# A change to a kernel

A Trainium2 kernel in Tile. Each change is traced through the code before it is run; then its result is given, and at the end why.

## The inputs

From the reference program:

~~~python
D_MODEL = 1024
BATCH = 1
SEQ = 512
DEPTH = 2
HEAD_DIM = 64
N_HEADS_TOTAL = D_MODEL // HEAD_DIM
A_Q_HEADS = N_HEADS_TOTAL // 4
A_KV_HEADS = max(1, A_Q_HEADS // 2)
B_HEADS = (N_HEADS_TOTAL - A_Q_HEADS) // 2
C_HEADS = N_HEADS_TOTAL - A_Q_HEADS - B_HEADS
A_Q_W = A_Q_HEADS * HEAD_DIM
A_KV_W = A_KV_HEADS * HEAD_DIM
B_W = B_HEADS * HEAD_DIM
C_W = C_HEADS * HEAD_DIM
MIX_W = A_Q_W + B_W + C_W
IN_COLS = A_Q_W + 2 * A_KV_W + 3 * B_W + 3 * C_W
GRID_W = 64
AXIAL_THETA = 10000.0
NA_ROWS_MAX = 8
NA_COLS = 16
C_BRANCHES = ((128, 1), (512, 4), (2048, 16))
ROPE_THETA = 500000.0
ROPE_DIMS = HEAD_DIM // 4
Q_BLOCK = 128
N_EXPERTS = 16
EC_CAPACITY = 2
D_FF_EXPERT = 1024
D_PLE = 256
EPS = 1e-6
NEG_INF = -1e30
kernel_name = "hybrid_parallel_heads_ec_moe_encoder"
_drawn_inputs = setup_inputs
def setup_inputs(seed: int = 0) -> dict:
    key = jax.random.key(seed)
    ks = jax.random.split(key, 20)
    f32 = jnp.float32
    nrm = lambda k, shape, sc: jax.random.normal(k, shape, f32) * sc
    gain = lambda k, shape: 1.0 + 0.05 * jax.random.normal(k, shape, f32)
    return {
        "x": nrm(ks[0], (BATCH, SEQ, D_MODEL), 1.0),
        "p": nrm(ks[1], (DEPTH, BATCH, SEQ, D_PLE), 1.0),
        "g_mix": gain(ks[2], (DEPTH, D_MODEL)),
        "w_in": nrm(ks[3], (DEPTH, D_MODEL, IN_COLS), D_MODEL ** -0.5),
        "qk_gain": gain(ks[4], (DEPTH, 3, 2, HEAD_DIM)),
        "na_bias": nrm(ks[5], (DEPTH, B_HEADS, 2 * NA_ROWS_MAX - 1, 2 * NA_COLS - 1), 0.1),
        "g_out": gain(ks[6], (DEPTH, MIX_W)),
        "w_out": nrm(ks[7], (DEPTH, MIX_W, D_MODEL), MIX_W ** -0.5),
        "g_ffn": gain(ks[8], (DEPTH, D_MODEL)),
        "w_router": nrm(ks[9], (DEPTH, D_MODEL, N_EXPERTS), D_MODEL ** -0.5),
        "w_gate": nrm(ks[10], (DEPTH, N_EXPERTS, D_MODEL, D_FF_EXPERT), D_MODEL ** -0.5),
        "w_up": nrm(ks[11], (DEPTH, N_EXPERTS, D_MODEL, D_FF_EXPERT), D_MODEL ** -0.5),
        "w_down": nrm(ks[12], (DEPTH, N_EXPERTS, D_FF_EXPERT, D_MODEL), D_FF_EXPERT ** -0.5),
        "g_ple": gain(ks[13], (DEPTH, D_MODEL)),
        "w_ple_gate": nrm(ks[14], (DEPTH, D_MODEL, D_MODEL), D_MODEL ** -0.5),
        "w_ple_proj": nrm(ks[15], (DEPTH, D_PLE, D_MODEL), D_PLE ** -0.5),
    }
def setup_inputs(seed=0):
    import zlib
    import numpy as np
    out = dict(_drawn_inputs(seed))
    spreads = {}
    factors = {'g_ple': 6.114}
    for name, (base, spread) in spreads.items():
        noise = np.random.default_rng([zlib.crc32(name.encode()), seed]).standard_normal(out[name].shape)
        drawn = base * np.exp(spread * noise) if base else spread * noise
        out[name] = __import__('jax').numpy.asarray(drawn.astype(out[name].dtype))
    for name, factor in factors.items():
        out[name] = (out[name] * factor).astype(out[name].dtype)
    return out
~~~

## The kernel

This version passes the check below. Parts that the changes do not touch are left out, as marked.

~~~python
from contextlib import ExitStack
import ml_dtypes
import numpy as np
import concourse.bass as bass
import concourse.tile as tile
from concourse import mybir
from concourse._compat import with_exitstack
from concourse.masks import make_identity
BF16 = mybir.dt.bfloat16
F32 = mybir.dt.float32
F32R = mybir.dt.float32r
U32 = mybir.dt.uint32
AF = mybir.ActivationFunctionType
ALU = mybir.AluOpType
AX = mybir.AxisListType
PSUM = bass.MemoryType.PSUM
DRAM = bass.MemoryType.DRAM
D = 1024
SEQ = 512
DEPTH = 2
IN_COLS = 2816
NE = 16
FF = 1024
DP = 256
EPS = 1e-6
BPAD = 16
NABIAS = 6 * 15 * 31
NEG = -1e30
SLOT = 2048
NSLOT = 18
IN_BLOCKS = (("cq", 1664, 384), ("ck", 2048, 384), ("cv", 2432, 384), ("a", 0, 512), ("bq", 512, 384),
             ("bk", 896, 384), ("bv", 1280, 384))
SET_EXP, SET_SILU, SET_SIG = "natural_log_exp_and_others", "silu_and_others", "sigmoid_and_others"
PACE = (1.0, 0.75, 0.8)
# ... lines 35 to 41 stand in the diff
    rows, cols = orig // 64, orig % 64
    def ang(pos, n, theta):
        inv = np.float32(theta) ** (-np.arange(0, n, 2, dtype=np.float32) / np.float32(n))
        return pos.astype(np.float32)[:, None] * inv[None, :].astype(np.float32)
    ar, ac, a1 = ang(rows, 32, 10000.0), ang(cols, 32, 10000.0), ang(orig, 16, 500000.0)
    cosa = np.concatenate([np.cos(ar), np.cos(ar), np.cos(ac), np.cos(ac)], 1)
    sina = np.concatenate([-np.sin(ar), np.sin(ar), -np.sin(ac), np.sin(ac)], 1)
    cosc = np.concatenate([np.cos(a1), np.cos(a1)], 1)
    sinc = np.concatenate([-np.sin(a1), np.sin(a1)], 1)
    def tiles(a):
        return a.astype(np.float32).reshape(4, 128, -1).transpose(1, 0, 2).reshape(128, -1)
    rope = np.concatenate([tiles(cosa), tiles(sina), tiles(cosc), tiles(sinc)], 1)
    dd = np.abs(orig[:, None] - orig[None, :])
    n = ((dd <= 64).astype(int) + ((dd % 4 == 0) & (dd <= 256)) + (dd % 16 == 0))
    logn = np.where(n > 0, np.log(np.maximum(n, 1)), NEG)
    maskb = []
    for i, kc0 in ((0, 0), (1, 8), (3, 32)):
        c = 16 * i + np.arange(128) // 8
        kc = kc0 + np.arange(256) // 8
        cs = np.clip(c - 8, 0, 48)
        ok = (kc[None, :] >= cs[:, None]) & (kc[None, :] < cs[:, None] + 16)
        maskb.append(np.where(ok, 0.0, NEG))
    p, f, t = np.arange(128)[:, None], np.arange(128)[None, :], np.arange(7)[None, :, None] - 3
    before = (f % 8 < p % 8)[:, None, :] | ((f % 8 == p % 8)[:, None, :] & (16 * t + (f // 8 - p // 8)[:, None, :] < 0))
# ... lines 66 to 69 left out
class Slots:
# ... lines 71 to 80 left out
    def want(self, key, loads):
        self.queue.append((key, loads))
# ... lines 83 to 116 left out
    def tile(self, i):
        self.free.remove(i)
        t = self.lent.get(i, self.pool).tile([128, SLOT], F32, tag=f"slot{i}", name=f"slot{i}", bufs=1)
        self.where[id(t)] = (i, t)
        return t
# ... lines 122 to 125 left out
    def give(self, *tiles):
        for t in tiles:
            self.free.append(self.where.pop(id(t))[0])
        self.pump()
class Side:
    def __init__(self):
        self.queue = []
        self.credit = 0.0
        self.pace = 1.0
    def start(self, items, pace):
        self.queue.extend(items)
        self.pace = pace
        self.credit = 0.0
    def step(self, cost):
        if not self.queue:
            return
        self.credit += cost * self.pace
        while self.queue and self.credit > 0:
            c, f = self.queue.pop(0)
            f()
            self.credit -= c
    def drain(self):
        while self.queue:
            self.queue.pop(0)[1]()
@with_exitstack
def trunk(ctx: ExitStack, tc: tile.TileContext, x, p, w_in, qk_gain, na_bias, w_out,
# ... lines 152 to 158 stand in the diff
    h = pool.tile([128, 4, D], F32, name="h")
    slots = Slots(nc, pool)
    side = Side()
    class Phase:
        def __init__(self, name, side="left"):
            self.cm = tc.tile_pool(name=name, bufs=1, side=side, reuse_waits="tile")
            self.pool = self.cm.__enter__()
        def tile(self, n, tag, bufs=1, p=128):
            return self.pool.tile([p, n], F32, tag=tag, name=tag, bufs=bufs)
        def close(self):
            self.cm.__exit__(None, None, None)
    bk = [pps.tile([128, 512], F32, name=f"bank{i}") for i in range(8)]
    MAIN, FREE = (0, 1, 2, 3), (4, 5, 6, 7)
    PAIRS = ((0, 1), (2, 3), (4, 5), (6, 7))
    def rows_ap(ap, i, c0=0, n=D):
        return bass.AP(tensor=ap.tensor, offset=ap.offset + 16 * i * D + c0,
                       ap=[[D, 16], [64 * D, 8], [1, n]])
    def plan(l):
        for name, c0, w in IN_BLOCKS:
            for hf in range(2):
                slots.want((l, name, hf),
                           [(lambda t, w=w: t[:, 0:4 * w].rearrange("q (k c) -> q k c", k=4),
                             w_in[l, 512 * hf:512 * hf + 512, c0:c0 + w].rearrange("(k q) c -> q k c", q=128))])
# ... lines 182 to 189 left out
        mat(("out",), w_out[l], (2, 3))
        slots.want((l, "out", 0),
                   [(lambda t, s=s: t[64 * s:64 * s + 64, :].rearrange("q (k f) -> q k f", k=2),
                     w_out[l, 128 * s:128 * s + 128, :].rearrange("(k q) f -> q k f", q=64)) for s in range(2)])
        mat(("out",), w_out[l], (1,))
        for e in range(0, NE, 2):
            if e == 2 * EMBED:
                chunks(("pp",), w_ple_proj[l])
            for name, w in (("g", w_gate), ("u", w_up), ("d", w_down)):
                for i in range(4):
                    for j in range(2):
                        slots.want((l, name, e + j, i), [(lambda t: t, w[l, e + j, i])])
        chunks(("ple",), w_ple_gate[l])
    ph = Phase("init")
    vrow = ph.tile(128, "vrow", p=64)
    S.dma_start(out=vrow, in_=gains)
    for l in range(depth):
        plan(l)
    nc.sync.dma_start(out=h[:, 0, :], in_=rows_ap(x, 0))
    slots.keep(NSLOT - 1)
    for t in range(1, 4):
        nc.sync.dma_start(out=h[:, t, :], in_=rows_ap(x, t))
    ident = pool.tile([128, 128], F32, name="ident")
# ... lines 213 to 219 stand in the diff
    st = pool.tile([128, 60], F32, name="st")
    def rsqrt(dst, ms, a, b):
        S.activation(a, ms, AF.Ln)
        S.activation(a, a, AF.Exp, scale=-0.5)
        V.scalar_tensor_tensor(b, a, -0.5, a, ALU.mult, ALU.mult)
        V.tensor_mul(b, b, ms)
        V.scalar_tensor_tensor(dst, b, 1.5, a, ALU.add, ALU.mult)
    ss4, ms4, ta4, tb4 = (st[:, 4 * i:4 * i + 4] for i in range(4))
    rtok = st[:, 16:20]
    rtok2 = st[:, 20:24]
    lsm = [st[:, 24 + 4 * i:28 + 4 * i] for i in range(3)]
    tokf = st[:, 36:44]
    gatec = st[:, 44:52]
    rslot = st[:, 52:60]
    def unused(n):
        return ph.pool.tile([128, D], BF16, tag="unused", name="unused", bufs=1)[:, 0:n]
    def square_sum(t):
        S.activation(unused(D), h[:, t, :], AF.Square, accum_out=ss4[:, t:t + 1])
    def rstd_chain():
        V.tensor_scalar(ms4, ss4, 1.0 / D, EPS, ALU.mult, ALU.add)
        rsqrt(rtok, ms4, ta4, tb4)
    live = [0]
    def split(src, n, c=None):
        if c is None:
            live[0] += 1
            c = ph.tile(1024, "ch", 4)
        hi, lo = c[:, 0:n], c[:, 512:512 + n]
        S.copy(hi.bitcast(F32R), src)
        G.tensor_tensor(lo.bitcast(F32R), src, hi, ALU.subtract)
        return hi.bitcast(F32R), lo.bitcast(F32R)
    def evac_split(hi, lo, b, g):
        S.activation(hi.bitcast(F32R), b, AF.Copy, scale=g)
        V.scalar_tensor_tensor(lo.bitcast(F32R), b, g, hi, ALU.mult, ALU.subtract)
    def four(t):
        return t.rearrange("q (j s) -> q j s", j=4)
    def tile_T(t, banks, hi, lo=None, g=None):
        for f in range(2):
# ... lines 257 to 263 stand in the diff
            if lo is None:
                if f == 0:
                    S.copy(four(hi[f])[:, :, c], four(b))
                else:
                    V.tensor_copy(four(hi[f])[:, :, c], four(b))
            else:
                for j in range(4):
                    evac_split(four(hi[f])[:, j, c], four(lo[f])[:, j, c], b[:, 128 * j:128 * j + 128], g(4 * f + j))
    class Project:
        def __init__(self, banks, n, lhs, wsrc, ks=range(8), lead=0, tail=2, pre=None, fin=None, used=None):
            self.banks, self.n, self.lhs, self.wsrc = banks, n, lhs, wsrc
            self.pre, self.fin, self.used = pre, fin, used
            self.ks = list(ks)
            nk = len(self.ks)
            tail = min(tail, nk)
            self.lead = lead
            self.order = [(i, t) for t in range(4) for i in range(lead)]
            self.order += [(i, t) for i in range(lead, nk - tail) for t in range(4)]
            self.order += [(i, t) for t in range(4) for i in range(nk - tail, nk)]
            self.parts = []
            self.given = 0
            self.begun = 0
        def give(self, parts):
            self.parts.extend(parts)
            self.given = len(parts)
        def ensure(self, upto):
            while len(self.parts) <= min(upto, len(self.ks) - 1) and live[0] < 4:
# ... lines 291 to 294 left out
                self.parts.append(split(src, self.n))
# ... lines 296 to 301 left out
        def run(self, at=None, nxt=None):
            at = {i: list(v) for i, v in (at or {}).items()}
# ... lines 304 to 309 left out
            for i, t in self.order:
                if i > begun:
                    self.ensure(i + 2)
                    begun = i
                    for f in at.pop(i, []):
# ... lines 315 to 319 left out
                b = bk[self.banks[t]][:, 0:self.n]
                a = self.lhs(0, k)[:, 128 * t:128 * t + 128].bitcast(F32R)
                c = self.lhs(1, k)[:, 128 * t:128 * t + 128].bitcast(F32R)
                mm(b, a, wh, start=seen[t] == 0, stop=False)
                mm(b, a, wl, start=False, stop=False)
                mm(b, c, wh, start=False, stop=seen[t] == nk - 1)
# ... lines 326 to 334 left out
            for i in sorted(at):
                for f in at[i]:
# ... lines 337 to 374 left out
    ph, pa = Phase("mix"), Phase("attention", "right")
    slots.keep(NSLOT - 3)
    layer = Layer(0)
    for l in range(depth):
# ... lines 379 to 381 left out
        sa = ph.tile(368, "sa")
# ... lines 383 to 400 left out
        wr = ph.tile(256, "wr").rearrange("q (k e) -> q k e", k=8)
# ... lines 402 to 410 left out
        def fin_qk(t):
            raw[t] = pa.tile(384, "raw", 4)
            S.copy(raw[t], bk[MAIN[t]][:, 0:384])
        def post_qk(nq, nk, gq, mode, par, dst):
# ... lines 415 to 420 left out
            rows = dict(raw)
            def stat(t):
                sq = pa.tile(384, "w")
                S.activation(sq[:, 0:w], rows[t][:, 0:w], AF.Square)
                V.tensor_reduce(ss[:, t, :], heads(sq[:, 0:w]), axis=AX.X, op=ALU.add)
            def chain():
                V.tensor_tensor(msv, ss, rtok2[:, :, None].to_broadcast([128, 4, nh]), ALU.mult)
# ... lines 428 to 432 left out
                V.tensor_tensor(rq, tv, rtok[:, :, None].to_broadcast([128, 4, nh]), ALU.mult)
            def norm(t):
                y = heads(rows[t][:, 0:w])
                V.tensor_tensor(y, y, rq[:, t, :, None].to_broadcast([128, nh, 64]), ALU.mult)
                for a, b, g in ((0, nq, gq), (nq, nh, gq + 1)):
                    if b > a and not (mode == "b" and b == nq):
                        V.tensor_tensor(y[:, a:b], y[:, a:b], gain[:, g, None, :].to_broadcast([128, b - a, 64]),
                                        ALU.mult)
                if mode == "a":
                    z = heads(pa.tile(384, "w")[:, 0:w])
                    for hf in range(2):
                        zo = z.rearrange("q a (x f d) -> q a x f d", x=2, f=2)[:, :, :, hf, :]
                        yi = y.rearrange("q a (x f d) -> q a x f d", x=2, f=2)[:, :, :, 1 - hf, :]
                        sv = sina[:, t].rearrange("q (x f d) -> q x f d", x=2, f=2)[:, :, hf, :]
                        V.tensor_tensor(zo, yi, sv[:, None].to_broadcast([128, nh, 2, 16]), ALU.mult)
                    V.tensor_tensor(y, y, cosa[:, t, None, :].to_broadcast([128, nh, 64]), ALU.mult)
                    V.tensor_tensor(y, y, z, ALU.add)
                elif mode == "c":
                    z = pa.tile(384, "w")[:, 0:16 * nh].rearrange("q (a d) -> q a d", d=16)
                    for hf in range(2):
                        V.tensor_tensor(z[:, :, 8 * hf:8 * hf + 8], y[:, :, 8 - 8 * hf:16 - 8 * hf],
                                        sinc[:, t, None, 8 * hf:8 * hf + 8].to_broadcast([128, nh, 8]), ALU.mult)
                    V.tensor_tensor(y[:, :, 0:16], y[:, :, 0:16],
                                    cosc[:, t, None, :].to_broadcast([128, nh, 16]), ALU.mult)
                    V.tensor_tensor(y[:, :, 0:16], y[:, :, 0:16], z, ALU.add)
# ... lines 458 to 464 stand in the diff
                else:
                    V.tensor_copy(d, four(b)[:, 0:nh // 2, :])
            return {0: [lambda: stat(0), lambda: stat(1)], 1: [lambda: stat(2), lambda: stat(3), chain],
                    2: [lambda: norm(0)], 3: [lambda: norm(1)], 4: [lambda: tr(0), lambda: norm(2)],
                    5: [lambda: tr(1), lambda: norm(3)], 6: [lambda: tr(2)], 7: [lambda: tr(3)]}
        def fin_v(c0, dst):
            n = dst.shape[2]
            return lambda t: S.activation(dst[:, t, :], bk[MAIN[t]][:, c0:c0 + n], AF.Copy, scale=rtok[:, t:t + 1])
        def stats_h():
            stats()
            V.tensor_tensor(rtok2, rtok, rtok, ALU.mult)
        def gains_h():
            tc.keep_in_program_order(V.tensor_tensor(gain[:, 3], gain[:, 2], gain[:, 3], ALU.mult))
            tc.keep_in_program_order(G.tensor_tensor(wr[:, :, 0:16], wr[:, :, 0:16], gcols[:, 2, l, :, None].to_broadcast([128, 8, 16]), ALU.mult))
        groups = {"c": (640, 384, 0), "a": (0, 256, 1), "b": (256, 384, 2)}
        mt, mts, og = {}, [], {}
        class Attention:
            SB = (4, 5)
            def __init__(self, kind, pairs, ptb):
                self.kind, self.pairs, self.ptb = kind, pairs, ptb
                self.units = []
                for pi in range(len(pairs)):
                    for hf in range(2):
                        for q in ((0,) if kind == "b" else (0, 1)):
                            for s in range(2):
                                self.units.append((2 * pi + hf, s, q))
                self.pw, self.ow = {}, {}
            def qk(self, n):
                hp, _, q = self.units[n]
                pr = self.pairs[hp // 2]
# ... lines 495 to 498 left out
                for t, k0, o, w in spans:
                    for s in range(2):
                        r = slice(64 * s, 64 * s + 64)
                        mm(bk[self.SB[s]][:, o:o + w], pr["q"][r, 128 * t:128 * t + 128], pr["k"][r, k0:k0 + w],
                           start=True, stop=True)
            def soft(self, n):
                hp, s, q = self.units[n]
                b = bk[self.SB[n % 2]]
                pp = self.pw[n] = pa.tile(512, "p", 3)
                parts = 2 if self.kind == "b" else 1
                i0 = parts * n % 32
                for i in range(parts):
                    w = 512 // parts
                    nm, ls = negm[:, i0 + i:i0 + i + 1], lsum[:, i0 + i:i0 + i + 1]
                    pv, sv = pp[:, w * i:w * i + w], b[:, w * i:w * i + w]
                    if self.kind == "a":
                        V.tensor_reduce(nm, sv, axis=AX.X, op=ALU.max, negate=True)
                        S.activation(pv, sv, AF.Exp, bias=nm, accum_out=ls)
                        continue
                    if self.kind == "b":
                        t = 2 * (hp % 2) + i
                        bias = bmt[(2 * (hp // 2) + s) % 2][:, 256 * (0, 1, 1, 2)[t]:256 * (0, 1, 1, 2)[t] + 256]
                    else:
                        bias = four(logn)[:, 2 * (hp % 2) + q, :]
                    V.tensor_tensor_reduce(pv, in0=sv, in1=bias, scale=-1.0, scalar=3e38, op0=ALU.add, op1=ALU.min,
                                           accum_out=nm)
                    S.activation(pv, pv, AF.Exp, bias=nm, scale=-1.0, accum_out=ls)
                r = rl[:, i0:i0 + parts]
                V.reciprocal(r, lsum[:, i0:i0 + parts])
                for i in range(parts):
                    pv = pp[:, w * i:w * i + w]
                    V.tensor_scalar(pv, pv, r[:, i:i + 1], None, ALU.mult)
                hd = 2 * (hp // 2) + s
                if self.kind == "b" and hp % 2 == 1 and hd + 2 < 6:
                    prep_b(hd + 2)
            def pt(self, hp, s):
                return self.ptb[(2 * hp + s) % 4]
            def tr(self, n):
                hp, s, q = self.units[n]
# ... lines 538 to 544 stand in the diff
                    dst = four(self.pt(hp, s))[:, :, 128 * q:128 * q + 128]
                if n % 2 == 0:
                    S.copy(dst, four(b))
                else:
                    V.tensor_copy(dst, four(b))
            def pv(self, hp):
                pr = self.pairs[hp // 2]
                b = bank()
                if self.kind == "b":
                    for i in range(2):
                        t = 2 * (hp % 2) + i
                        for c in range(2):
                            for s in range(2):
                                src = self.pt(hp, s)[:, 256 * i + 128 * c:256 * i + 128 * c + 128]
                                v0 = pr["v"][s]
                                if t in (0, 3):
                                    vv = vb[:, (t // 3) * 2 + c, v0:v0 + 64]
                                else:
                                    vv = vsh[t - 1 + c][:, v0:v0 + 64]
                                mm(b[64 * s:64 * s + 64, 128 * i:128 * i + 128], vv, src, start=c == 0, stop=c == 1)
                else:
                    vt = va if self.kind == "a" else vc
                    for c in range(4):
                        for s in range(2):
                            v0 = pr["v"][s]
                            mm(b[64 * s:64 * s + 64, 0:256], vt[:, c, v0:v0 + 64],
                               self.pt(hp, s)[:, 256 * c:256 * c + 256], start=c == 0, stop=c == 3)
                k = groups[self.kind][0] // 128 + pr["j"]
                if k not in mt:
                    if len(mt) % 2 == 0:
                        mts.append(slots.take())
                    u = four(mts[-1])
                    mt[k] = (u[:, 2 * (len(mt) % 2), :], u[:, 2 * (len(mt) % 2) + 1, :])
                if self.kind not in og:
                    og[self.kind] = ph.tile(512, "squares")
                c = slice(256 * (hp % 2), 256 * (hp % 2) + 256)
                evac_split(mt[k][0][:, c], mt[k][1][:, c], b[:, 0:256], gcols[:, 1, l, k:k + 1])
                if hp < 2:
                    S.activation(og[self.kind][:, c], b[:, 0:256], AF.Square)
                else:
                    sq = pa.tile(256, "ot")
                    S.activation(sq, b[:, 0:256], AF.Square)
                    G.tensor_tensor(og[self.kind][:, c], og[self.kind][:, c], sq, ALU.add)
            def scale(self):
# ... lines 589 to 591 left out
                for t in range(4):
                    mm(b[:, t:t + 1], og[self.kind][:, 128 * t:128 * t + 128], ones, start=True, stop=True)
                V.tensor_scalar(gms[:, sl], b[:, 0:4], 1.0 / w, EPS, ALU.mult, ALU.add)
                rsqrt(grs[:, sl], gms[:, sl], gta[:, sl], gtb[:, sl])
            def items(self, end=None, owed=None):
# ... lines 597 to 601 left out
                def add(n, c, f):
                    due.setdefault(n, []).append((c, f))
# ... lines 604 to 610 left out
                for n in range(nu + 3):
                    if n % 2 == 0 and n + 2 < nu:
                        res.append((0.9, lambda n=n: soft2(n + 2)))
                    if n < nu:
                        res.append((0.43, lambda n=n: self.tr(n)))
# ... lines 616 to 632 left out
        cqk.append(slots.take())
# ... lines 634 to 668 left out
        bqk.append(slots.take())
# ... lines 670 to 705 left out
        for i in range(3):
            S.dma_start(out=vsh[i][0:64, :], in_=vb[64:128, i, :])
            S.dma_start(out=vsh[i][64:128, :], in_=vb[0:64, i + 1, :])
        slots.keep(1)
        slots.give(*xs)
        def wo_at(hf):
            def at(k):
# ... lines 713 to 716 left out
            return at
        def residual(banks, hf, gn):
            def one(t):
                V.scalar_tensor_tensor(h[:, t, 512 * hf:512 * hf + 512], bk[banks[t]], grs[:, 4 * gn + t:4 * gn + t + 1],
                                       h[:, t, 512 * hf:512 * hf + 512], ALU.mult, ALU.add)
            return one
        def free_wo(ks):
            def used(k):
                if k in ks:
                    slots.done((l, "out", k // 2))
            return used
        def out_project(kind, ks, hf, banks, last=(), **kw):
            res = residual(banks, hf, groups[kind][2])
            fin = kw.pop("fin", None)
            def both(t):
                res(t)
                if fin:
                    fin(t)
            return Project(banks, 512, lambda part, k: mt[k][part], wo_at(hf), ks, tail=1, fin=both,
                           used=free_wo(last) if hf else None, **kw)
        hs = []
        rows = dram.tile([SEQ, D], F32, name=f"rows{l}")
        sh = ph.tile(8, "sh").rearrange("q (f t) -> q f t", f=2)
        def router_T(t, f):
            if not hs:
                hs.extend(slots.take() for _ in range(2))
# ... lines 743 to 749 stand in the diff
            else:
                S.copy(dst, four(b))
            S.activation(unused(512), h[:, t, 512 * f:512 * f + 512], AF.Square,
                         accum_out=sh[:, f, t:t + 1])
        def router_mm(t):
            for k in range(8):
                mm(bk[0][32 * t:32 * t + 32, 0:128], wr[:, k, :], four(hs[k // 4])[:, k % 4, 128 * t:128 * t + 128],
                   start=k == 0, stop=k == 7, tile_position=(0, 32 * t))
        def free_b(n):
            if n > 11:
                slots.give(*bqk, bias["vbt"], *bias["tiles"], *ptx)
        def tail(t):
            G.dma_start(out=rows[128 * t:128 * t + 128, :], in_=h[:, t, :])
            if t > 0:
                router_T(t - 1, 1)
            if t > 1:
                router_mm(t - 2)
        group["b"] = Attention("b", six(*bqk), [ptx[0][:, 512 * i:512 * i + 512] for i in range(4)])
        side.start(group["b"].items(free_b, group["a"].scale), PACE[2])
        po = [out_project("c", (5, 6, 7), 0, MAIN), out_project("c", (5, 6, 7), 1, MAIN, last=(7,)),
              out_project("a", (0, 1), 0, MAIN), out_project("a", (0, 1), 1, MAIN, last=(1,)),
              out_project("b", (2, 3, 4), 0, MAIN),
              out_project("b", (2, 3, 4), 1, FREE, last=(3, 4), fin=tail)]
# ... lines 773 to 782 left out
        po[5].run({i: [lambda t=t: router_T(t, 0) for t in ((0, 1), (2,), (3,))[i]] for i in range(3)})
        router_T(3, 1)
        router_mm(2)
        router_mm(3)
        slots.give(*mts)
        if stop == "attn":
            break
        V.tensor_scalar(sh[:, 0], sh[:, 0], 1.0 / D, EPS, ALU.mult, ALU.add)
        V.scalar_tensor_tensor(ms4, sh[:, 1], 1.0 / D, sh[:, 0], ALU.mult, ALU.add)
        rsqrt(rtok, ms4, ta4, tb4)
        ph.close()
        phT = Phase("pt")
        pos = phT.tile(64, "pos").rearrange("q (t e) -> q t e", t=4)
        tgv = phT.tile(72, "tgv").rearrange("q (t c) -> q t c", t=4)
        aff = tgv[:, :, 2:18]
        phX = Phase("lent")
        slots.lend(phX.pool, NLENT)
        ph = Phase("moe")
        slots.give(*hs)
        slots.keep(0)
        G.iota(tgv[:, :, 0], pattern=[[128, 4]], base=0, channel_multiplier=1,
               allow_small_or_imprecise_dtypes=True)
        iot = ph.tile(64, "iot")
# ... lines 806 to 812 stand in the diff
        V.tensor_tensor(aff, aff, rtok[:, :, None].to_broadcast([128, 4, 16]), ALU.mult)
        S.activation(aff, aff, AF.Exp)
        V.tensor_reduce(lsm[1], aff, axis=AX.X, op=ALU.add)
        V.reciprocal(lsm[2], lsm[1])
        V.tensor_tensor(aff, aff, lsm[2][:, :, None].to_broadcast([128, 4, 16]), ALU.mult)
        tc.keep_in_program_order(S.preload_act_table_set(SET_SILU))
        G.tensor_copy(tgv[:, :, 1], rtok)
        xt, ohg, xg = {}, {}, {}
        ids = ph.pool.tile([128, NE // 2], U32, name="ids")
        def rank(g, then=None):
# ... lines 823 to 832 stand in the diff
                    V.scalar_tensor_tensor(ph.pool.tile([128, 512], BF16, tag="less", name="less", bufs=2),
                                           bk[6 + j], aff[:, t, e:e + 1], order[:, 128 * (3 - t):128 * (3 - t) + 512],
                                           ALU.subtract, ALU.is_gt, accum_out=pos[:, t, e:e + 1])
# ... lines 836 to 851 stand in the diff
            V.tensor_copy(rslot[:, g:g + 1], bk[7][:, 1:2])
# ... lines 853 to 862 stand in the diff
                    take(g, k, t, bk[b][:, 128 * i:128 * i + 128])
            for i, k in enumerate(ks):
# ... lines 865 to 882 stand in the diff
                if k % 2 == 0:
                    S.activation(x[:, k, :], b, AF.Copy, scale=gcols[:, 2, l, k:k + 1])
                else:
                    V.tensor_scalar(x[:, k, :], b, gcols[:, 2, l, k:k + 1], None, ALU.mult)
        def expert_mm(banks, lhs, e, name, at=None):
            for i in range(4):
                for f in (at or {}).get(i, ()):
                    f()
                ws = [slots.get((l, name, e + j, i)).rearrange("q (k f) -> q k f", k=2) for j in range(2)]
                for kk in range(2):
                    k = 2 * i + kk
                    for c in range(2):
                        for j in range(2):
                            mm(bk[banks[c]][64 * j:64 * j + 64, :], lhs(j, k), ws[j][:, kk, 512 * c:512 * c + 512],
                               start=k == 0, stop=k == 7)
                for j in range(2):
                    slots.done((l, name, e + j, i))
        def slot_onehot(g, two):
            oh = ph.tile(512, "oh")
            if two:
                oh = oh.bitcast(F32R)
            for i in range(8):
                V.tensor_scalar(oh[:, 64 * i:64 * i + 64], iot, 64.0 * i, tokf[:, g:g + 1], ALU.add, ALU.is_equal)
            return oh
        def combine(oh, y, ts_=range(4), banks=(4, 5, 6)):
            for t in ts_:
                for c in range(2):
                    b = bk[banks[(2 * t + c) % len(banks)]]
                    for i, v in enumerate(y):
                        mm(b, oh[:, 128 * t:128 * t + 128], v[:, c], start=i == 0, stop=i == len(y) - 1)
                    V.tensor_tensor(h[:, t, 512 * c:512 * c + 512], h[:, t, 512 * c:512 * c + 512], b, ALU.add)
# ... lines 914 to 920 stand in the diff
            n = 0
            for t in range(4):
                for f in range(2):
                    b = bk[4 + n % 3]
                    n += 1
                    for k in range(2):
                        mm(b, pT[:, k, 128 * t:128 * t + 128], wp[:, k, 512 * f:512 * f + 512],
                           start=k == 0, stop=k == 1)
                    S.copy(ppv(t, f), b)
            slots.done((l, "pp", 0))
        def halves(t):
            return t.rearrange("q (c n) -> q c n", c=2)
        def ready(k):
            if k % 2 == 0:
                S.activation(xt[0][:, k, :], bk[2 + k][:, 0:128], AF.Copy, scale=gcols[:, 2, l, k:k + 1])
            else:
                V.tensor_scalar(xt[0][:, k, :], bk[2 + k][:, 0:128], gcols[:, 2, l, k:k + 1], None, ALU.mult)
        def first(t):
            pick(0, t)
            for k in range(4 if t < 3 else 2):
                take(0, k, t, bk[2 + k][:, 0:128])
        def second():
# ... lines 943 to 948 stand in the diff
        ready(1)
        prev = None
# ... lines 951 to 979 stand in the diff
                    return pps_[t // 2][:, 1024 * (t % 2) + 512 * f:1024 * (t % 2) + 512 * f + 512]
                ple_proj()
                slots.give(px)
# ... lines 983 to 997 stand in the diff
                pT = px[:, 1024:2048].rearrange("q (k s) -> q k s", k=2)
                for t in range(4):
                    nc.sync.dma_start(out=pin[:, t, :],
                                in_=bass.AP(tensor=p.tensor, offset=p.offset + l * SEQ * DP + 16 * t * DP,
                                            ap=[[DP, 16], [64 * DP, 8], [1, DP]]))
            oh = slot_onehot(pr, True)
            y = [halves(ph.tile(1024, n)).bitcast(F32R) for n in ("hid", "xg")]
            for c in range(2):
                S.activation(y[0][:, c], bk[4 + c], AF.Copy, scale=gatec[:, pr:pr + 1])
# ... lines 1007 to 1012 stand in the diff
            break
        def wg_at(hf):
            def at(k):
                if not slots.has((l, "ple", k // 2)):
                    return None
                w = slots.get((l, "ple", k // 2))
                return w.rearrange("q (k f) -> q k f", k=2)[:, k % 2, 512 * hf:512 * hf + 512]
            return at
        wt = slots.take()
        first = [split(wg_at(0)(k), 512, wt[:, 1024 * k:1024 * k + 1024]) for k in range(2)]
        combine(*prev, (0, 1), MAIN)
        es = [slots.take() for _ in range(4)]
        last = l == depth - 1
        def pre_e(t):
            if t in (1, 2):
                combine(*prev, (t + 1,), MAIN)
            tile_T(t, PAIRS[3 - t % 2], es[0:2], es[2:4], lambda k: gcols[:, 3, l, k:k + 1])
        pre_e(0)
        pre_e(1)
        combine(*prev, (3,), MAIN)
        ph.close()
        slots.unlend()
# ... lines 1035 to 1037 left out
        ph, pa = Phase("mix"), Phase("attention", "right")
# ... lines 1039 to 1044 left out
        def stats_e():
            stats()
            tc.keep_in_program_order(S.preload_act_table_set(SET_SIG))
        def gate(banks, hf):
            def one(t):
                g = pa.tile(512, "p", 3)
                S.activation(g, bk[banks[t]], AF.Sigmoid, scale=rtok[:, t:t + 1])
# ... lines 1052 to 1057 left out
        def fin_e(t):
            g1(t)
            if t == 3:
                tc.keep_in_program_order(S.preload_act_table_set(SET_EXP))
# ... lines 1062 to 1073 left out
    if stop:
        if ph:
            ph.close()
# ... lines 1077 to 1082 left out
    else:
        ph.close()
# ... lines 1085 to 1088 left out
def layout(inputs):
    arrays = {n: np.ascontiguousarray(inputs[n]) for n in _INS}
    arrays["na_bias"] = np.pad(arrays["na_bias"][:, :, ::-1, ::-1].reshape(DEPTH, NABIAS), ((0, 0), (BPAD, BPAD)))
    w = arrays["w_in"].copy()
# ... lines 1093 to 1104 left out
def kernel(**inputs):
# ... lines 1106 to 1109 left out
    for name, a in layout(inputs).items():
        arrays[f"in_{name}_dram"] = a
        args.append(nc.dram_tensor(f"in_{name}_dram", a.shape, mybir.dt.from_np(a.dtype), kind="ExternalInput").ap())
    for i, (shape, dtype) in enumerate(_OUTS):
        args.append(nc.dram_tensor(f"out_{i}_dram", shape, mybir.dt.from_np(np.dtype(dtype)),
# ... lines 1115 to 1119 left out
~~~

## The check

Each version is built for the chip and then run in the instruction-level simulator with its race detector on. The run must end, and the outputs must be finite and agree with the reference within bounds. A version can fail by a data race, a semaphore race, a deadlock, NaN or inf, wrong values, a read of memory that it has not written, or a refusal by the build. The simulator fills memory that was never written with NaN and refuses most reads of bytes that still belong to an earlier tile. Tile gives a tile its slot at its first write; tiles of one tag take their slots in the order in which the code first writes them, while other ready work may be reordered; a deadlock over slots is found when the kernel is built.

## Change 1, to the kernel above

~~~diff
--- before.py
+++ after.py
@@ -35,7 +35,7 @@
 BIAS_AT = 5
 KEEP = (9, 3, 2, 4)
 NEARLY, NLENT = 3, 2
-EMBED = 4
+EMBED = 5
 def host_constants():
     tp = np.arange(SEQ)
     orig = (tp % 8) * 64 + tp // 8
@@ -152,7 +152,15 @@
           w_router, w_gate, w_up, w_down, w_ple_gate, w_ple_proj, gains, cst_rope, cst_logn, cst_maskb, cst_order, out, depth=DEPTH, stop=None):
     nc = tc.nc
     V, S, G, T = nc.vector, nc.scalar, nc.gpsimd, nc.tensor
-    mm = T.matmul
+    pinned = [False]
+    def placed(m):
+        if pinned[0]:
+            tc.keep_in_program_order(m)
+        return m
+    def mm(*a, **k):
+        return placed(T.matmul(*a, **k))
+    def transpose(*a):
+        return placed(T.transpose(*a))
     pool = ctx.enter_context(tc.tile_pool(name="sb", bufs=1))
     pps = ctx.enter_context(tc.tile_pool(name="ps", bufs=1, space=PSUM))
     dram = ctx.enter_context(tc.tile_pool(name="dram", bufs=1, space=DRAM))
@@ -213,7 +221,7 @@
     make_identity(nc, ident)
     S.preload_act_table_set(SET_EXP)
     gcols = pool.tile([128, 4, 2, 8], F32, name="gcols")
-    T.transpose(bk[7][:, 0:64], vrow, ident[0:64, 0:64])
+    transpose(bk[7][:, 0:64], vrow, ident[0:64, 0:64])
     V.tensor_copy(gcols.rearrange("q a l k -> q (a l k)"), bk[7][:, 0:64])
     ph.close()
     order = pool.tile([128, 896], BF16, name="order")
@@ -257,7 +265,7 @@
             b = bk[banks[f]]
             for j in range(4):
                 k = 4 * f + j
-                T.transpose(b[:, 128 * j:128 * j + 128], h[:, t, 128 * k:128 * k + 128], ident)
+                transpose(b[:, 128 * j:128 * j + 128], h[:, t, 128 * k:128 * k + 128], ident)
         for f in range(2):
             b = bk[banks[f]]
             c = slice(128 * t, 128 * t + 128)
@@ -458,7 +466,7 @@
             def tr(t):
                 b = bank()
                 for j in range(nh // 2):
-                    T.transpose(b[:, 128 * j:128 * j + 128], rows[t][:, 128 * j:128 * j + 128], ident)
+                    transpose(b[:, 128 * j:128 * j + 128], rows[t][:, 128 * j:128 * j + 128], ident)
                 d = four(dst)[:, 0:nh // 2, 128 * t:128 * t + 128]
                 if t % 2 == 0:
                     S.copy(d, four(b)[:, 0:nh // 2, :])
@@ -538,7 +546,7 @@
                 b = bank()
                 pp = self.pw.pop(n)
                 for c in range(4):
-                    T.transpose(b[:, 128 * c:128 * c + 128], pp[:, 128 * c:128 * c + 128], ident)
+                    transpose(b[:, 128 * c:128 * c + 128], pp[:, 128 * c:128 * c + 128], ident)
                 if self.kind == "b":
                     dst = four(self.pt(hp, s)[:, 0:512])
                 else:
@@ -743,7 +751,7 @@
             b = bk[1 + (t + f) % 3]
             for j in range(4):
                 k = 4 * f + j
-                T.transpose(b[:, 128 * j:128 * j + 128], h[:, t, 128 * k:128 * k + 128], ident)
+                transpose(b[:, 128 * j:128 * j + 128], h[:, t, 128 * k:128 * k + 128], ident)
             dst = four(hs[f])[:, :, 128 * t:128 * t + 128]
             if (t + f) % 2:
                 V.tensor_copy(dst, four(b))
@@ -806,7 +814,7 @@
         G.iota(iot, pattern=[[1, 64]], base=0, channel_multiplier=0, allow_small_or_imprecise_dtypes=True)
         lg = ph.tile(512, "oh")[:, 0:128]
         V.tensor_copy(lg, bk[0][:, 0:128])
-        T.transpose(bk[5][:, 0:128], lg, ident)
+        transpose(bk[5][:, 0:128], lg, ident)
         logit = bk[5][:, 0:128].rearrange("q (t e) -> q t e", t=4)[:, :, 0:16]
         V.tensor_reduce(lsm[0], logit, axis=AX.X, op=ALU.max)
         V.tensor_tensor(aff, logit, lsm[0][:, :, None].to_broadcast([128, 4, 16]), ALU.subtract)
@@ -823,10 +831,7 @@
             for j in range(2):
                 e = 2 * g + j
                 for t in range(4):
-                    m = T.transpose(bk[6 + j][:, 128 * t:128 * t + 128], aff[:, t, e:e + 1].to_broadcast([128, 128]),
-                                    ident)
-                    if g == 1:
-                        tc.keep_in_program_order(m)
+                    transpose(bk[6 + j][:, 128 * t:128 * t + 128], aff[:, t, e:e + 1].to_broadcast([128, 128]), ident)
             for t in range(4):
                 for j in range(2):
                     e = 2 * g + j
@@ -836,16 +841,14 @@
                 if then:
                     then(t)
         def begin(g, x):
-            ohg[g] = ph.tile(512, "oh").rearrange("q (t e s) -> q t e s", t=4, e=2)
+            ohg[g] = ph.tile(512, "pick").rearrange("q (t e s) -> q t e s", t=4, e=2)
             xt[g] = x.rearrange("q (k s) -> q k s", k=8)
         def pick(g, t):
             V.tensor_tensor(ohg[g][:, t], iot[:, None, :].to_broadcast([128, 2, 64]),
                             pos[:, t, 2 * g:2 * g + 2, None].to_broadcast([128, 2, 64]), ALU.is_equal)
         def number(g):
             for t in range(4):
-                m = mm(bk[7][:, 0:18], ohg[g][:, t].rearrange("q e s -> q (e s)"), tgv[:, t], start=t == 0, stop=t == 3)
-                if g == 0:
-                    tc.keep_in_program_order(m)
+                mm(bk[7][:, 0:18], ohg[g][:, t].rearrange("q e s -> q (e s)"), tgv[:, t], start=t == 0, stop=t == 3)
             V.tensor_copy(tokf[:, g:g + 1], bk[7][:, 0:1])
             if g > 0:
                 V.tensor_copy(ids[:, g:g + 1], bk[7][:, 0:1])
@@ -853,10 +856,7 @@
             for j in range(2):
                 V.tensor_copy(gatec[64 * j:64 * j + 64, g:g + 1], bk[7][64 * j:64 * j + 64, 2 + 2 * g + j:3 + 2 * g + j])
         def take(g, k, t, b):
-            m = mm(b, h[:, t, 128 * k:128 * k + 128], ohg[g][:, t].rearrange("q e s -> q (e s)"), start=t == 0,
-                   stop=t == 3)
-            if g == 0:
-                tc.keep_in_program_order(m)
+            mm(b, h[:, t, 128 * k:128 * k + 128], ohg[g][:, t].rearrange("q e s -> q (e s)"), start=t == 0, stop=t == 3)
         def fetch(g, ks, b):
             for i, k in enumerate(ks):
                 for t in range(4):
@@ -865,18 +865,18 @@
                 S.activation(xt[g][:, k, :], bk[b][:, 128 * i:128 * i + 128], AF.Copy, scale=gcols[:, 2, l, k:k + 1])
         def choose(g):
             rank(g)
-            ohg[g] = ph.tile(512, "oh").rearrange("q (t e s) -> q t e s", t=4, e=2)
+            ohg[g] = ph.tile(512, "pick").rearrange("q (t e s) -> q t e s", t=4, e=2)
             for t in range(4):
                 pick(g, t)
+        def bring(g):
             number(g)
-        def bring(g):
             xg[g] = ph.tile(1024, "xg")
             G.indirect_dma_start(out=xg[g], out_offset=None, in_=rows[:, :],
                                  in_offset=bass.IndirectOffsetOnAxis(ap=ids[:, g:g + 1], axis=0))
         def turn(g, banks):
             x = xt[g] = ph.tile(1024, "xt").rearrange("q (k s) -> q k s", k=8)
             for k in range(8):
-                T.transpose(bk[banks[k // 4]][:, 128 * (k % 4):128 * (k % 4) + 128], xg[g][:, 128 * k:128 * k + 128],
+                transpose(bk[banks[k // 4]][:, 128 * (k % 4):128 * (k % 4) + 128], xg[g][:, 128 * k:128 * k + 128],
                             ident)
             for k in range(8):
                 b = bk[banks[k // 4]][:, 128 * (k % 4):128 * (k % 4) + 128]
@@ -914,7 +914,7 @@
         def embed():
             for k in range(2):
                 for t in range(4):
-                    T.transpose(bk[6 + k][:, 128 * t:128 * t + 128], pin[:, t, 128 * k:128 * k + 128], ident)
+                    transpose(bk[6 + k][:, 128 * t:128 * t + 128], pin[:, t, 128 * k:128 * k + 128], ident)
                 S.copy(pT[:, k, :], bk[6 + k])
         def ple_proj():
             wp = slots.get((l, "pp", 0)).rearrange("q (k f) -> q k f", k=2)
@@ -943,6 +943,7 @@
             for k in (2, 3):
                 take(0, k, 3, bk[2 + k][:, 0:128])
                 ready(k)
+        pinned[0] = True
         begin(0, ph.tile(1024, "xt"))
         rank(0, first)
         ready(0)
@@ -951,29 +952,31 @@
         last_pair = NE // 2 - 1
         for pr in range(NE // 2):
             e = 2 * pr
-            at = {1: [second, lambda: fetch(0, (4, 5), 2)], 2: [lambda: fetch(0, (6, 7), 3)]}
             if prev:
-                at = {1: [lambda: combine(*prev)]}
+                at = {1: [lambda: combine(*prev, (0, 1))], 2: [lambda: combine(*prev, (2, 3))]}
                 if pr < last_pair:
-                    at[2] = [lambda: bring(pr + 1)]
+                    at[2].append(lambda: bring(pr + 1))
+            else:
+                at = {1: [second, lambda: fetch(0, (4, 5), 2)],
+                      2: [lambda: fetch(0, (6, 7), 3), lambda: number(0), lambda: choose(1)]}
             expert_mm((0, 1), lambda j, k: xt[pr][:, k, 64 * j:64 * j + 64], e, "g", at)
             hid = halves(ph.tile(1024, "hid"))
-            if pr == 0:
-                number(0)
             for c in range(2):
                 S.activation(hid[:, c], bk[c], AF.Silu, scale=rslot[:, pr:pr + 1])
-            if pr == 0:
-                choose(1)
-                bring(1)
-            elif pr + 2 <= last_pair:
-                choose(pr + 2)
-            expert_mm((2, 3), lambda j, k: xt[pr][:, k, 64 * j:64 * j + 64], e, "u")
+            expert_mm((2, 3), lambda j, k: xt[pr][:, k, 64 * j:64 * j + 64], e, "u",
+                      {} if prev else {1: [lambda: bring(1)]})
             for c in range(2):
                 V.scalar_tensor_tensor(hid[:, c], bk[2 + c], rslot[:, pr:pr + 1], hid[:, c], ALU.mult, ALU.mult)
-            if pr == 0:
-                choose(2)
-            if pr < last_pair:
-                turn(pr + 1, (7, 6))
+            if 0 < pr < last_pair:
+                turn(pr + 1, (4, 5))
+            for c in range(2):
+                for j in range(4):
+                    transpose(bk[c][:, 128 * j:128 * j + 128], hid[:, c, 128 * j:128 * j + 128], ident)
+            hdt = ph.tile(1024, "hid").rearrange("q (k s) -> q k s", k=8)
+            for c in range(2):
+                S.copy(hdt[:, 4 * c:4 * c + 4, :], bk[c].rearrange("q (k s) -> q k s", k=4))
+            if pr + 2 <= last_pair:
+                choose(pr + 2)
             if pr == EMBED:
                 embed()
                 def ppv(t, f):
@@ -983,15 +986,10 @@
             if pr == last_pair:
                 slots.layer = l + 1
                 slots.keep(5 if l == depth - 1 else 9)
-            for c in range(2):
-                for j in range(4):
-                    T.transpose(bk[c][:, 128 * j:128 * j + 128], hid[:, c, 128 * j:128 * j + 128], ident)
-            hdt = ph.tile(1024, "hid").rearrange("q (k s) -> q k s", k=8)
-            for c in range(2):
-                S.copy(hdt[:, 4 * c:4 * c + 4, :], bk[c].rearrange("q (k s) -> q k s", k=4))
             if pr == EMBED - 1:
                 slots.keep(3)
-            expert_mm((4, 5), lambda j, k: hdt[:, k, 64 * j:64 * j + 64], e, "d")
+            expert_mm((4, 5), lambda j, k: hdt[:, k, 64 * j:64 * j + 64], e, "d",
+                      {} if pr else {3: [lambda: turn(1, (2, 3))]})
             if pr == EMBED - 1:
                 px, *pps_ = [slots.take() for _ in range(3)]
                 pin = px[:, 0:1024].rearrange("q (t c) -> q t c", t=4)
@@ -1007,6 +1005,7 @@
                 V.scalar_tensor_tensor(y[1][:, c], bk[4 + c], gatec[:, pr:pr + 1], y[0][:, c].bitcast(F32),
                                        ALU.mult, ALU.subtract)
             prev = (oh, y)
+        pinned[0] = False
         tc.keep_in_program_order(S.preload_act_table_set(SET_EXP))
         if stop == "moe":
             combine(*prev)
~~~

### Trace

1. The diff, in order.
 - `EMBED` goes 4 to 5. It moves the `("pp",)` request in `plan`, `keep(3)`, the three `take()` calls and `embed()`.
 - `mm` and `transpose` become wrappers that call `keep_in_program_order` while `pinned[0]` is true. Every printed `T.transpose` becomes `transpose`.
 - `rank`, `number` and `take` lose their private pins.
 - `begin` and `choose` use a new tag `pick` (512 fp32, one buffer) in place of `oh`.
 - `number` moves from `choose` to `bring`.
 - `pinned[0]` is set before `begin(0, ...)` and cleared after the pair loop.
 - The pair loop is reordered: `combine(prev)` is split over i=1 and i=2, `number(0)` and `choose(1)` sit inside the first gate, `bring(1)` inside the first up, `turn(1,(2,3))` inside the first down. Other turns use banks 4 and 5. The hid transposes precede `choose(pr+2)` and `embed`.

2. Wrappers. Do all calls fit `transpose(*a)`? The printed ones pass output, input and identity by position. `mm(*a, **k)` forwards `start`, `stop` and `tile_position`. Both return the instruction. `pinned` is a list, so the nested functions see the later assignment. The removed pins covered `rank(1)`, `number(0)` and `take(0,...)`; all of these now run with `pinned[0]` true, so none is lost.

3. Can pinning TensorE close a cycle? A cycle needs a pinned instruction to wait for work that depends on a later matmul. The following steps check producers in written order, for tags and for banks.

4. Tag `pick`, first trips. `begin(0)` makes buffer 0. `first` writes it by `pick(0,t)`, and `take` reads it. In pair 0, i=1: `second`, then `fetch(0,(4,5),2)`. At i=2: `fetch(0,(6,7),3)`, `number(0)`, then `choose(1)`. The last readers of `ohg[0]` therefore precede the first write of `ohg[1]`. `bring(1)` in up i=1 runs `number(1)`, the sole reader of `ohg[1]`. `choose(2)` follows up.
 Middle, pair 3: `bring(4)` reads `ohg[4]` in the gate, then `choose(5)` replaces it. Last: pair 5 runs `choose(7)` and pair 6 runs `bring(7)`. Pair 7 does neither. No index is skipped, and no one-hot is replaced before its reader.

5. Tag `oh`. `lg` is read by the transpose to bank 5 before the loop. `slot_onehot(pr)` comes at the end of a pair; its readers are `combine(*prev,(0,1))` and `(2,3)` in the next gate, before the next `slot_onehot`. Previously `choose` shared this buffer; now a `choose` cannot disturb it. Pair 7's `oh` is used only after the loop, inside the phase.

6. Tag `xg`, one buffer. Pair 0: `bring(1)` gathers, `turn(1,(2,3))` reads it in down i=3, and only afterwards does `y[1]` take the tag. Pair 1: both halves of `combine` read that `y[1]`; at i=2 `(2,3)` stands in the list before the appended `bring(2)`. The gather comes after the final read. `turn(2,(4,5))` then reads it, before this pair's `y[1]`. Had `bring` run at i=1 the split would leave old reads behind; it does not.

7. Tag `hid`. `y[0]` of the previous pair is last read at gate i=2; `hid` is created after the whole gate. The eight transposes read `hid`, then `hdt` is written by the two copies, then down reads `hdt`, then `y[0]` is written. Each replacement follows the last reader.

8. Tag `xt`. `turn(1)` writes `xt[1]` during pair 0's down; `xt[0]` was last read in up. For pairs 1 to 6 the turn follows up. Pair 7 uses `xt[7]` from pair 6. `xt[pr+1]` is ready before the next gate in every trip.

9. Is the data for pair 0 ready? Gate k=4,5 is used at i=2, after `fetch(0,(4,5),2)` at i=1. Gate k=6,7 is used at i=3, after the fetch at i=2. `number(0)` produces `rslot[:,0:1]` at i=2; the Silu reads it after the gate. `ids[:,1:2]` is written by `number(1)` in `bring(1)`, ahead of the gather. The gather reads `rows`, the DRAM copy, so `combine` changing `h` cannot affect it. The `h` reads of `take(0,...)` all precede pair 1's `combine`.

10. PSUM banks. Gate accumulates in 0 and 1; inside it run `second` in 4 and 5, fetches in 2 and 3, `number` in 7, `rank` in 6 and 7, and combines in 4, 5, 6. None touches 0 or 1. Up holds 2 and 3; `bring(1)` uses only 7. Down holds 4 and 5; does `turn(1)` hit an open group? It uses 2 and 3, whose up values the VectorE multiply has consumed. The later turns write 4 and 5 before down starts there with `start=k == 0`. `first` leaves partial sums in banks 2 to 5; `second` closes its groups before later users. The Trainium skill's PSUM page says `first_mm` clears bits for the whole bank in the written quadrants, so interleaved groups in one bank would be fatal; here `number` runs its four steps on bank 7 together, before or after a complete rank. Cross-engine bank reads and writes are tracked dependencies.

11. Pair 5 with the new `EMBED`: `choose(7)` finishes with banks 6 and 7 in written order, `embed` transposes into them, and `ple_proj` uses 4, 5, 6. Turn's copies out of 4 and 5 are already written. Down then starts 4 and 5. `pin` was loaded at the end of pair 4, and `px`, `pps_` are taken there, so the reads have a writer.

12. Slots. `plan` puts `pp` before pair 5's weights, when e=10. `keep(3)` comes before pair 4's down and the takes after it: request, reservation and use all move together. `pp` is released in pair 5, two pairs before the end. The bodies of `take`, `keep` and `lend` are left out; how they treat lent slots is not decided here, though nothing printed ties them to pair 4.

13. Space. Visible long-lived tiles: h 16384, ident 512, order 1792, gcols 256, st 240, slots 147456, giving 166640 bytes. Visible tiles of the expert stage: pt 544, lent 16384, iot 256, oh 2048, hid 4096, xt 4096, xg 4096, less 2048, ids 32, giving 33600. With `pick` 2048 the sum is 202288, against about 208 KiB, 212992, in the Trainium skill's SBUF page. That is about 10 KiB less; tiles in the left-out lines are not counted.

14. Operands: no new engine or dtype combination. `pick` tiles are fp32 and both matmul operands stay fp32. The table set stays Silu, with Copy already used beside it.

15. Forecast: every one-buffer tag is replaced after its last reader, so program order on TensorE is feasible. The riskiest access is `bring(pr+1)` writing `xg` over the `y[1]` of a split combine; `at[2].append(lambda: bring(pr + 1))`, behind `combine(*prev, (2, 3))`, closes it. The remaining doubt is slot bookkeeping in the omitted lines. A pass is expected.

Verdict before the run: it passes the check (chance of passing: 86 in 100).

### Result

The version passed the check. It also gave the right result on a Trainium2 chip.

## Why change 1 passed

A near version deadlocked:

~~~text
DeadlockException: Deadlock detected!
Tile oh_3109 (needed by I-3110, InstTensorScalarPtr from kernel.py::905) is waiting for a slot of tag 'oh' (without tag= or offset=, a tile's tag is its name) of pool 'moe' (bufs=1); all of that tag's slots are held by oh_3039.
Tile slot6_3156 (needed by I-3157, InstDMACopy from kernel.py::104) is waiting for a slot of tag 'slot6' (without tag= or offset=, a tile's tag is its name) of pool 'sb' (bufs=1); all of that tag's slots are held by slot6_2865.
[cut]
~~~

From that version to this one:

~~~diff
--- before.py
+++ after.py
@@ -842,5 +842,5 @@
                     then(t)
         def begin(g, x):
-            ohg[g] = ph.tile(512, "oh").rearrange("q (t e s) -> q t e s", t=4, e=2)
+            ohg[g] = ph.tile(512, "pick").rearrange("q (t e s) -> q t e s", t=4, e=2)
             xt[g] = x.rearrange("q (k s) -> q k s", k=8)
         def pick(g, t):
@@ -866,5 +866,5 @@
         def choose(g):
             rank(g)
-            ohg[g] = ph.tile(512, "oh").rearrange("q (t e s) -> q t e s", t=4, e=2)
+            ohg[g] = ph.tile(512, "pick").rearrange("q (t e s) -> q t e s", t=4, e=2)
             for t in range(4):
                 pick(g, t)
~~~

The change moves `number(g)` out of `choose` into `bring`, so the one-hot of `choose(pr + 2)` now lives from before one pair's down product into the next pair's gate. In pair 0, `choose(2)` writes `ohg[2]`, and `oh = slot_onehot(pr, True)` follows before `bring(2)` reads it. The line that keeps this right is `ohg[g] = ph.tile(512, "pick")` in `choose`: the two one-hots use different one-buffer tags.

The near version gave both the tag `oh`. There `slot_onehot` needs the slot of `ohg[2]`, which is freed only after `number(2)`. That matmul stands in pair 1 behind `combine(*prev, (0, 1))` and `combine(*prev, (2, 3))`, which read the tile from `slot_onehot`, and all of these TensorE instructions are pinned. This is a cycle.

The message shows `oh_3109`, needed by the `InstTensorScalarPtr` I-3110, waiting for `oh_3039` in pool `moe` (bufs=1). `slot_onehot` fills its tile with `V.tensor_scalar`; the holder is likely `ohg[2]`, and the pair number is not named. The `slot6` wait is likely a consequence, as weights are not released.

The deciding rule, from the message and the stated slot behaviour, is that a one-buffer tag must be free of its old tile before the next first write. In the version before the change, `choose` itself ran `number(g)`, which protected the shared tag.

The trace in hindsight. The forecast was right. Step 5, with step 4, decided it: `pick` is replaced after `number`, and "now a choose cannot disturb it" names the separation from `oh`, though it does not follow the shared-tag cycle. Two remarks in step 10 are wrong, without effect on the forecast. `first` completes the groups in banks 2 and 3 and leaves partial sums only in banks 4 and 5. Interleaved groups in one bank are fatal only where they share a quadrant: `expert_mm` interleaves its two `j` groups in one bank safely, because they write partitions 0-63 and 64-127. The recount of the visible tiles agrees: 166640 + 33600 + 2048 = 202288 bytes. Step 13 rests on a guess that the lent tiles add 16384 bytes, and step 12 on left-out `Slots` lines; the passing build settles that space and slot order suffice. The run on the chip also settles the result there. The trace named no second fault.

To carry over. When a change moves the last reader of a one-buffer tile to a later stage, list every other tile of that tag first written in between, and check whether that reader is pinned behind an instruction which needs the newer tile.
